# A change to a kernel

A Trainium2 kernel in raw Bass. Each change is traced through the code before it is run; then its result is given, and at the end why.

## The inputs

From the reference program:

~~~python
D_MODEL = 1024
BATCH = 1
SEQ = 1024
DEPTH = 1
DEC_BATCH = 8
DEC_SEQ = 8
PAST_LEN = 8192
PAGE_SIZE = 128
HEAD_DIM = 64
N_RET_HEADS = 8
N_ATT_HEADS = 8
RET_WIDTH = N_RET_HEADS * HEAD_DIM
ATT_WIDTH = N_ATT_HEADS * HEAD_DIM
MIX_WIDTH = RET_WIDTH + ATT_WIDTH
W_IN_COLS = 4 * RET_WIDTH + 3 * ATT_WIDTH
RET_CHUNK = 128
DIL_PATTERNS = ((128, 1), (512, 4), (2048, 16))
MAX_WINDOW = 2048
ATT_BLOCK = 128
N_BUCKETS = 32
MAX_DISTANCE = 2048
ROPE_BASE = 10000.0
D_FF = -(-8 * D_MODEL // (3 * 256)) * 256
NORM_EPS = 1e-6
GN_EPS = 1e-5
kernel_name = 'hymba_retention_dilated_swa_decoder_step'
_drawn_inputs = setup_inputs
def setup_inputs(seed: int = 0) -> dict:
    key = jax.random.key(seed)
    ks = jax.random.split(key, 20)
    f32 = jnp.float32
    L = min(MAX_WINDOW, PAST_LEN)
    nrm = lambda k, shape, s: jax.random.normal(k, shape, f32) * s
    gain = lambda k, shape: 1.0 + 0.05 * jax.random.normal(k, shape, f32)
    return {
        'x_prompt': nrm(ks[0], (BATCH, SEQ, D_MODEL), 1.0),
        'x_sample': nrm(ks[1], (DEC_BATCH, DEC_SEQ, D_MODEL), 1.0),
        'state_ret': nrm(ks[2], (DEPTH, DEC_BATCH, N_RET_HEADS, HEAD_DIM, HEAD_DIM), 1.0),
        'cache_k_win': nrm(ks[3], (DEPTH, DEC_BATCH, L, N_ATT_HEADS, HEAD_DIM), 1.0),
        'cache_v_win': nrm(ks[4], (DEPTH, DEC_BATCH, L, N_ATT_HEADS, HEAD_DIM), 1.0),
        'rel_bias': nrm(ks[5], (N_BUCKETS, N_ATT_HEADS), 0.5),
        'w_in': nrm(ks[6], (DEPTH, D_MODEL, W_IN_COLS), D_MODEL ** -0.5),
        'g_ret': gain(ks[7], (DEPTH, N_RET_HEADS, HEAD_DIM)),
        'w_out': nrm(ks[8], (DEPTH, MIX_WIDTH, D_MODEL), MIX_WIDTH ** -0.5),
        'g_pre_mix': gain(ks[9], (DEPTH, D_MODEL)),
        'g_post_mix': gain(ks[10], (DEPTH, D_MODEL)),
        'g_pre_ffn': gain(ks[11], (DEPTH, D_MODEL)),
        'g_post_ffn': gain(ks[12], (DEPTH, D_MODEL)),
        'w_gu': nrm(ks[13], (DEPTH, D_MODEL, 2 * D_FF), D_MODEL ** -0.5),
        'w_down': nrm(ks[14], (DEPTH, D_FF, D_MODEL), D_FF ** -0.5),
    }
def setup_inputs(seed=0):
    import zlib
    import numpy as np
    out = dict(_drawn_inputs(seed))
    spreads = {}
    factors = {}
    for name, (base, spread) in spreads.items():
        noise = np.random.default_rng([zlib.crc32(name.encode()), seed]).standard_normal(out[name].shape)
        drawn = base * np.exp(spread * noise) if base else spread * noise
        out[name] = __import__('jax').numpy.asarray(drawn.astype(out[name].dtype))
    for name, factor in factors.items():
        out[name] = (out[name] * factor).astype(out[name].dtype)
    return out
~~~

## The kernel

This version passes the check below. Parts that the changes do not touch are left out, as marked.

~~~python
import numpy as np
from contextlib import ExitStack
import concourse.bass as bass
from concourse import mybir
F32 = mybir.dt.float32
F32R = mybir.dt.float32r
ALU = mybir.AluOpType
ACT = mybir.ActivationFunctionType
AXX = mybir.AxisListType.X
D_MODEL, SEQ, DEC_B, DEC_T, PAST = 1024, 1024, 8, 8, 8192
HD, NH, NPAIR = 64, 8, 4
WID = NH * HD
# ... lines 13 to 17 left out
KT = D_MODEL // 128
PT = SEQ // 128
TT = PT + 1
# ... lines 21 to 36 left out
    rows = np.zeros((N_BUCKETS + 1,) + d.shape, np.float32)
    b = t5_bucket(np.maximum(d, 0))
    for n in range(N_BUCKETS):
        rows[n] = (b == n) & (c > 0)
    rows[N_BUCKETS] = np.where(c > 0, np.log(np.maximum(c, 1)), NEG)
# ... lines 42 to 76 left out
    rows = [16 * p + j for j in range(WIDE)]
    rows += [REST + 16 * (p // 4) + 8 + 2 * (p % 4) + j for j in range(2)]
    rows += [np.where(p < DEC_T, L + p, 10 * L)]
    rows = np.stack(rows)
# ... lines 81 to 99 left out
def known(t, value):
    return isinstance(t, int) and t == value
# ... lines 102 to 107 left out
        sb = lambda n, s: ctx.enter_context(nc.sbuf_tensor(n, s, F32))
        self.A = A
# ... lines 110 to 113 left out
        self.qk_landed, self.vg_landed = ([nc.alloc_semaphore(f"{n}_landed{i}") for i in range(2)] for n in ("qk", "vg"))
# ... lines 115 to 120 left out
    def load_qk(self, eng, z, t, par, rows=128):
        eng.dma_start(self.zr[0:rows, par, 0:2].rearrange("p a h d -> p (a h d)"),
                      z[bass.ds(t * 128, rows), 0:2 * WID]).then_inc(self.qk_landed[par], 16)
    def load_vg(self, eng, z, t, par, rows=128):
        eng.dma_start(self.zr[0:rows, par, 2:4].rearrange("p a h d -> p (a h d)"),
                      z[bass.ds(t * 128, rows), 2 * WID:4 * WID]).then_inc(self.vg_landed[par], 16)
def in_projection(nc, A, z, h_hi, h_lo, ident, kept, tab, ret):
    GROUPS = ZC // WID
    HK = KT // 2
# ... lines 130 to 133 left out
        sb = lambda n, s, d=F32: ctx.enter_context(nc.sbuf_tensor(n, s, d))
        ps = lambda n, s: ctx.enter_context(nc.psum_tensor(n, s, F32))
        sem = lambda n: nc.alloc_semaphore("p1_" + n)
        w_raw = sb("w_raw", [128, 2, HK, WID])
# ... lines 138 to 151 left out
        w_landed = [sem(f"w_landed{i}") for i in range(2)]
# ... lines 153 to 247 left out
                def evacuate(c, t):
                    n = tile_rows(t)
                    act.wait_ge(z_done, TT * c + t + 1)
                    if not isinstance(c, int) or c > 0 or t >= 3:
                        act.wait_ge(z_stored[t % 3], 48 * c + 16 * (t // 3))
                    act.copy(z_out[128 - n:128, t % 3, :], z_ps[t % 3][128 - n:128, :]).then_inc(z_evac, 1)
# ... lines 254 to 282 left out
                def normalise(t):
                    n = tile_rows(t)
                    dve.wait_ge(squared, t + 1)
                    dve.tensor_scalar(stat[0:n, 1, t:t + 1], stat[0:n, 0, t:t + 1], 1.0 / D_MODEL, EPS,
                                      ALU.mult, ALU.add).then_inc(mean_ready, 1)
                    dve.wait_ge(rstd_ready, t + 1)
                    dve.tensor_scalar(xn[0:n, t % 2, :], xt[0:n, t % 2, :], stat[0:n, 2, t:t + 1], None,
                                      ALU.mult).then_inc(xn_ready, 1)
# ... lines 291 to 368 left out
def by(t):
    return t + 2
def diagonal(t4, par):
    return t4[HD * par:HD * par + HD, :, HD * par:HD * par + HD]
class DistanceTables:
    K, KEYS = N_BUCKETS + 1, STILES * 128
    rows = staticmethod(lambda g: 66 if g == 2 else 99)
    def __init__(self, nc, ctx, A, tab, bias_p, bias_s):
        sb = lambda n, s, d=F32: ctx.enter_context(nc.sbuf_tensor(n, s, d))
        sem = lambda n: nc.alloc_semaphore("p0_" + n)
        self.A, self.tab, self.bias_p, self.bias_s = A, tab, bias_p, bias_s
# ... lines 380 to 383 left out
        self.ps = ctx.enter_context(nc.psum_tensor("table_ps", [128, 512], F32))
# ... lines 385 to 387 left out
    def load(self, sp):
        sp.wait_ge(self.ones_set, 1)
        for n in range(3):
            sp.dma_start(self.rel[n * self.K:n * self.K + N_BUCKETS, :], self.A["rel_bias"]).then_inc(self.landed, 16)
        sp.dma_start(self.whose[:, :], self.A["c_whose"]).then_inc(self.landed, 16)
# ... lines 393 to 431 left out
        sb = lambda n, s, d=F32: ctx.enter_context(nc.sbuf_tensor(n, s, d))
        ps = lambda n, s: ctx.enter_context(nc.psum_tensor(n, s, F32))
        sem = lambda n: nc.alloc_semaphore("p2_" + n)
# ... lines 435 to 438 left out
        qT = sb("qT2", [128, NPAIR, 128])
        kT = sb("kT2", [128, 2, NPAIR, 128])
# ... lines 441 to 443 left out
        S = sb("S", [128, 2, NPAIR, 128])
# ... lines 445 to 456 left out
        qk_landed, vg_landed, rope_landed, tab_landed = ret.qk_landed, ret.vg_landed, ret.rope_landed, ret.tab_landed
# ... lines 458 to 487 left out
                def store(t, par, rows=128):
                    sp.wait_ge(mix_ready, by(t))
                    sp.dma_start(mix[bass.ds(t * 128, rows), 0:WID], mixr[0:rows, par, :]).then_inc(mix_stored[par], 16)
# ... lines 491 to 495 left out
                def step(t, par):
                    if not known(t, PT - 1):
                        sp.wait_ge(qk_ready, by(t))
                        ret.load_qk(sp, z, t + 2, par, NS if known(t, SAMPLE - 2) else 128)
                    if not known(t, 0):
                        store(t - 1, 1 - par)
                        ret.load_vg(sp, z, t + 1, 1 - par, NS if known(t, SAMPLE - 1) else 128)
# ... lines 503 to 560 left out
                def step(t, par, i=0):
                    decayed_keys(t, 128, kdec)
                    cosine(t + 1, 1 - par, next_lap(t, i))
                    decayed_state(t, par)
                    if not known(t, 0):
                        gain(t - 1)
                        late(t - 1)
# ... lines 568 to 597 left out
                def step(t, par, i=0):
                    evacuate(t, 128)
                    if not known(t, 0):
                        square(t - 1)
                    swish_gate(t, par, lap(t, par, i))
# ... lines 603 to 776 left out
                    mm.then_inc(update_done, 1)
def load_pair(eng, z, q_n, k_n, qk_landed, p):
# ... lines 779 to 952 stand in the diff
    eng.dma_start(K[:, par, WIDE:WIDE + 2, :].rearrange("p j c -> p (j c)"), rest(rows)).then_inc(landed[par], 16)
    eng.dma_start(K[0:DEC_T, par, STILES - 1, :], z[bass.ds(SEQ + b * DEC_T, DEC_T), 5 * WID:6 * WID]).then_inc(landed[par], 16)
def load_values(eng, A, z, V, landed, b, g):
    rows = window(A["cache_v_win"], b)
    if g < 2:
        eng.dma_start(V[:, 4 * g:4 * g + 4, :].rearrange("p j c -> p (j c)"), wide(rows, 4 * g, 4)).then_inc(landed[g], 16)
    else:
        eng.dma_start(V[:, WIDE:WIDE + 2, :].rearrange("p j c -> p (j c)"), rest(rows)).then_inc(landed[g], 16)
        eng.dma_start(V[0:DEC_T, STILES - 1, :], z[bass.ds(SEQ + b * DEC_T, DEC_T), 6 * WID:7 * WID]).then_inc(landed[g], 16)
# ... lines 962 to 967 left out
def sample_attention(nc, A, z, mix, bias_s, ident, K, V, K_landed, V_landed, ahead):
    RING, C, GROUPS = 4, NH * DEC_T, 3
    KEYS = STILES * 128
# ... lines 971 to 981 left out
    with ExitStack() as ctx:
        sb = lambda n, s, d=F32: ctx.enter_context(nc.sbuf_tensor(n, s, d))
        ps = lambda n, s: ctx.enter_context(nc.psum_tensor(n, s, F32))
        sem = lambda n: nc.alloc_semaphore("p4_" + n)
        K_hi, K_lo = (sb(n, [128, NPAIR, STILES, 128], F32R) for n in ("K_hi", "K_lo"))
        V_hi, V_lo = (sb(n, [128, STILES, WID], F32R) for n in ("V_hi", "V_lo"))
        q_n, q_b = sb("q_n4", [NS, WID]), sb("q_b", [128, 2, NPAIR, DEC_T])
# ... lines 989 to 991 left out
        E, P_T = sb("E4", [128, KEYS]), sb("P_T4", [128, STILES, 2, C], F32R)
        mins, least = sb("mins", [128, GROUPS]), sb("least4", [128, 1])
        total, share = sb("total4", [128, 1]), sb("share4", [128, 1])
        own, sum_t = sb("own", [128, WID]), sb("sum_t", [128, 128])
        O, out = sb("O4", [128, WID]), sb("out4", [DEC_T, WID])
        T_ps = [ps(f"T4_ps{i}", [128, 4, 128]) for i in range(RING)]
        S_ps = [ps(f"S4_ps{i}", [128, 512]) for i in range(GROUPS)]
        O_ps = ps("O_ps4", [128, WID])
# ... lines 1000 to 1011 left out
        with nc.Block() as block:
# ... lines 1013 to 1022 left out
                def store(b):
                    sp.wait_ge(out_ready, by(b))
                    sp.dma_start(mix[bass.ds(SEQ + b * DEC_T, DEC_T), WID:2 * WID], out[:, :]).then_inc(stored, 16)
# ... lines 1026 to 1089 left out
                def exp(b):
                    act.wait_ge(least_ready, b + 1)
                    act.wait_ge(share_ready, by(b - 1))
                    act.activation(E[:, :], E[:, :], ACT.Exp, bias=least[:, 0:1], scale=-1.0,
                                   accum_out=total[:, 0:1]).then_inc(P_ready, 1)
# ... lines 1095 to 1104 left out
                def evacuate(b):
                    act.wait_ge(sum_done, by(b))
                    act.wait_ge(stored, 16 * b + 16)
                    act.copy(out[:, :], O_ps[0:DEC_T, :]).then_inc(out_ready, 1)
# ... lines 1109 to 1198 left out
            def _(pe):
                pe.sem_inc(V_done, GROUPS)
                pe.sem_inc(sum_done, 1)
                def free(b, i):
                    if not known(b, 0) or i >= RING:
                        pe.wait_ge(lo_ready, entry(b, i) - RING + 1)
# ... lines 1205 to 1273 left out
                for p in range(NPAIR):
                    mm = pe.transpose(O_ps[:, NS * p:NS * p + NS], q_n[:, 128 * p:128 * p + 128], ident[0:NS, 0:NS])
                mm.then_inc(q_turned, 1)
                pe.wait_ge(q_ready, 2)
# ... lines 1278 to 1284 stand in the diff
        ps = lambda n, s: ctx.enter_context(nc.psum_tensor(n, s, F32))
# ... lines 1286 to 1291 stand in the diff
        g_post, g_rows, gT = sb("g_post", [128, D_MODEL]), sb("g_rows5", [KT, 128]), sb("gT5", [128, KT])
        stat, mhalf = sb("stat5", [128, 6]), sb("mhalf5", [128, 1])
        m_ps = [ps(f"m5_ps{i}", [128, HK, 128]) for i in range(2)]
        x_ps = [ps(f"x5_ps{i}", [128, HK, 128]) for i in range(2)]
        y_ps = [ps(f"y5_ps{i}", [128, D_MODEL]) for i in range(2)]
        m_landed, x_landed, xm_stored = ([sem(f"{n}{i}") for i in range(2)] for n in ("m_landed", "x_landed", "xm_stored"))
# ... lines 1298 to 1300 left out
        (m_turned, m_hi_ready, m_lo_ready, y_done, y_squared, y_mean, y_rstd, y_ready, xm_ready, xm_squared, xm_mean,
         xm_rstd, xn_ready, x_turned, hg_ready, hi_ready, lo_ready) = map(
            sem, ("m_turned", "m_hi_ready", "m_lo_ready", "y_done", "y_squared", "y_mean", "y_rstd", "y_ready", "xm_ready",
                  "xm_squared", "xm_mean", "xm_rstd", "xn_ready", "x_turned", "hg_ready", "hi_ready", "lo_ready"))
# ... lines 1305 to 1324 stand in the diff
                    sp.wait_ge(xm_ready, by(t))
                    sp.dma_start(x_mid[bass.ds(t * 128, rows), :], xm[0:rows, par, :]).then_inc(xm_stored[par], 16)
                x_p = A["x_prompt"][0]
                sp.dma_start(g_rows[:, :], A["g_pre_ffn"][0].rearrange("(k p) -> k p", p=128)).then_inc(g_landed, 16)
                load(0, 0, x_p[0:128, :])
                for k in range(HK, KT):
                    sp.wait_ge(w_lo_ready, k - HK + 1)
# ... lines 1332 to 1341 stand in the diff
                store(S, 0, NS)
                sp.wait_ge(xm_stored[0], 80)
                sp.wait_ge(xm_stored[1], 64)
            @block.gpsimd
            def _(pool):
# ... lines 1347 to 1351 left out
                def residual(t, par, i=0):
# ... lines 1353 to 1362 left out
                def low(t, n=128):
                    for q in range(2):
                        pool.wait_ge(hi_ready, half(t, q))
# ... lines 1366 to 1379 stand in the diff
                for s in (m_hi_ready, y_squared, xm_squared):
                    act.sem_inc(s, 1)
                act.sem_inc(hi_ready, 2)
                def mix_high(t, par):
                    act.wait_ge(m_turned, by(t))
# ... lines 1385 to 1391 stand in the diff
                    act.wait_ge(xm_ready, by(t - 1))
                    act.activation(y[:, :], y_ps[par][:, :], ACT.Square, accum_out=stat[:, 0:1]).then_inc(y_squared, 1)
# ... lines 1394 to 1397 left out
                def high(t, n=128):
                    for q in range(2):
                        act.wait_ge(hg_ready, half(t, q))
                        act.copy(h_hi[:, HK * q:HK * q + HK, bass.ds(t * 128, n)], hg[:, q, :, 0:n]).then_inc(hi_ready, 1)
                def step(t, par, i=0):
                    if not known(t, S):
                        mix_high(t + 1, 1 - par)
                    square_y(t, par)
                    if not known(t, 0):
                        high(t - 1)
                    square_x(t, par)
# ... lines 1409 to 1416 left out
            def _(dve):
                for s in (m_lo_ready, y_mean, y_ready, xm_mean, xn_ready):
                    dve.sem_inc(s, 1)
                dve.sem_inc(hg_ready, 2)
                def mix_low(t, par):
# ... lines 1422 to 1428 stand in the diff
                    dve.tensor_scalar(stat[:, 1:2], stat[:, 0:1], 1.0 / D_MODEL, EPS, ALU.mult, ALU.add).then_inc(y_mean, 1)
                    dve.wait_ge(y_rstd, by(t))
                    dve.scalar_tensor_tensor(y[:, :], y_ps[par][:, :], stat[:, 2:3], g_post[:, :], ALU.mult, ALU.mult).then_inc(y_ready, 1)
# ... lines 1432 to 1442 left out
                def step(t, par, i=0):
                    if not known(t, S):
                        mix_low(t + 1, 1 - par)
                    scale_y(t, par)
                    if not known(t, 0):
                        gain(t - 1)
                    scale_x(t, par)
# ... lines 1450 to 1461 left out
            def _(pe):
                for s in (m_turned, y_done):
                    pe.sem_inc(s, 1)
                pe.sem_inc(x_turned, 2)
# ... lines 1466 to 1472 stand in the diff
                    pe.wait_ge(m_lo_ready, by(t))
                    pe.wait_ge(y_ready, by(t - 2)) if (not isinstance(t, int) or t >= 2) else None
# ... lines 1475 to 1482 left out
                def turn_x(t):
                    pe.wait_ge(xn_ready, by(t))
                    for q in range(2):
                        pe.wait_ge(hg_ready, half(t - 1, q))
                        for k in range(HK):
                            c = (HK * q + k) * 128
                            mm = pe.transpose(x_ps[q][:, k, :], xn[:, c:c + 128], ident[:, :])
# ... lines 1490 to 1504 stand in the diff
    HK, SUB, GROUP_D = KT // 2, 2, 2 * TT
    GROUPS = D_FF // (128 * SUB)
    CHUNKS = ((0, 364), (364, 362), (726, 362))
    UNITS = SUB * len(CHUNKS)
# ... lines 1509 to 1511 left out
    rows = lambda t: slice(128 - tile_rows(t), 128)
    whole = lambda t: 4 + GROUP_D * (GROUPS - 1) + 2 * t + 2
    with ExitStack() as ctx:
        sb = lambda n, s, d=F32: ctx.enter_context(nc.sbuf_tensor(n, s, d))
        ps = lambda n, s: ctx.enter_context(nc.psum_tensor(n, s, F32))
        sem = lambda n: nc.alloc_semaphore("p6_" + n)
# ... lines 1518 to 1698 left out
                def scale(t):
                    dve.wait_ge(rstd_ready, t + 1)
                    dve.scalar_tensor_tensor(acc[rows(t), t, :], acc[rows(t), t, :], stat[rows(t), 2, t:t + 1],
                                             g_post[rows(t), :], ALU.mult, ALU.mult).then_inc(scaled, 1)
# ... lines 1703 to 1771 left out
OUTPUTS = {
    "y_prompt": (1, SEQ, D_MODEL), "y_sample": (DEC_B, DEC_T, D_MODEL),
    "state_p": (1, 1, NH, HD, HD), "k_prompt": (1, 1, SEQ, NH, HD), "v_prompt": (1, 1, SEQ, NH, HD),
    "state_s": (1, DEC_B, NH, HD, HD), "ks_sample": (1, DEC_B, L, NH, HD), "vs_sample": (1, DEC_B, L, NH, HD),
}
# ... lines 1777 to 1786 stand in the diff
                in_projection(nc, A, z, h_hi, h_lo, ident, kept, tab, ret)
        sems = lambda name, n: [nc.alloc_semaphore(f"{name}{i}") for i in range(n)]
        qk_landed, padded = nc.alloc_semaphore("qk_landed"), nc.alloc_semaphore("padded")
        K_landed, V_landed, w_landed = sems("K_landed", 2), sems("V_landed", 3), sems("w_landed", KT // 2)
        with_2_3, with_2_4, with_3_4, with_4_5 = ExitStack(), ExitStack(), ExitStack(), ExitStack()
        hold = lambda life, side, name, shape, dtype=F32: life.enter_context(nc.sbuf_tensor(name, shape, dtype, side=side))
        bias_s = hold(with_2_4, "right", "bias_s", [128, STILES * 128])
        bias_p = hold(with_2_3, "left", "bias_p", [128, NH, SEQ])
        q_n, k_n = (hold(with_2_3, "left", n, [128, PT, 128]) for n in ("q_n", "k_n"))
        retention(nc, A, z, mix, ident, ret, A["state_p"][0, 0], A["state_s"][0], tab, bias_p, bias_s,
                  lambda sp: load_pair(sp, z, q_n, k_n, qk_landed, 0))
        K, V = hold(with_3_4, "right", "K", [128, 2, STILES, WID]), hold(with_3_4, "right", "V", [128, STILES, WID])
        def clear_padding(pool):
            for pad in (K[:, 0, STILES - 1, :], K[:, 1, STILES - 1, :], V[:, STILES - 1, :]):
                pool.memset(pad, 0.0).then_inc(padded, 1)
        def load_first_window(sp):
            sp.wait_ge(padded, 3)
# ... lines 1804 to 1810 stand in the diff
        load_w_out = lambda sp: [load_out_piece(sp, A, w_raw, w_landed, k) for k in range(KT // 2)]
        sample_attention(nc, A, z, mix, bias_s, ident, K, V, K_landed, V_landed, load_w_out)
        with_3_4.close()
# ... lines 1814 to 1820 stand in the diff
    import concourse.bacc as bacc
# ... lines 1822 to 1825 left out
    A = {n: nc.dram_tensor(n, a.shape, mybir.dt.from_np(a.dtype), kind="ExternalInput").ap() for n, a in arrays.items()}
    for n, shape in OUTPUTS.items():
        A[n] = nc.dram_tensor(n, shape, F32, kind="ExternalOutput").ap()
# ... lines 1829 to 1831 left out
~~~

## The check

Each version is built for the chip and then run in the instruction-level simulator with its race detector on. The run must end, and the outputs must be finite and agree with the reference within bounds. A version can fail by a data race, a semaphore race, a deadlock, NaN or inf, wrong values, a read of memory that it has not written, or a refusal by the build. The simulator fills memory that was never written with NaN and refuses most reads of bytes that still belong to an earlier tile.

## Change 1, to the kernel above

~~~diff
--- before.py
+++ after.py
@@ -779,174 +779,239 @@
     rows = z[0:SEQ, :].rearrange("(t p) c -> p t c", p=128)
     for n, dst in enumerate((q_n, k_n)):
         eng.dma_start(dst[:, :, :], rows[:, :, bass.ds((4 + n) * WID + p * 128, 128)]).then_inc(qk_landed, 16)
-def prompt_attention(nc, A, z, mix, bias, ident, q_n, k_n, qk_landed, clear, ahead):
-    UNITS = 2 * PT
-    at = lambda p, u: UNITS * p + u + 3
+class Region:
+    def __init__(self, nc, lo, hi):
+        self.nc, self.next, self.hi = nc, lo, hi
+    def __call__(self, name, shape, dtype=F32):
+        here = self.next
+        self.next += 4 * int(np.prod(shape[1:]))
+        assert self.next <= self.hi, name
+        return self.nc.alloc_sbuf_tensor_at(name, shape, dtype, offset=here)
+def prompt_attention(nc, A, z, mix_t, bias, ident, q_n, k_n, qk_landed, clear, ahead, spare):
+    UNITS, LAST = NPAIR * PT, NPAIR * PT - 1
+    RING, PER_PAIR = 3, 28
+    pair, tile = (lambda g: g // PT), (lambda g: g % PT)
+    parts = lambda g: 1 if tile(g) < 4 else 2
+    def turn_at(g, r, i):
+        p, t = pair(g), tile(g)
+        n = 4 + PER_PAIR * p + (2 * t if t < 4 else 8 + 4 * (t - 4)) + r * parts(g) + i
+        return n + 4 if t == PT - 1 and p < NPAIR - 1 else n
+    def prep_at(p, i):
+        return i if p == 0 else 4 + PER_PAIR * (p - 1) + 20 + i
+    on_act = lambda n: n % RING == RING - 1
+    act_count = lambda n: (n + 1) // RING
+    dve_count = lambda n: n + 1 - (n + 1) // RING
     with ExitStack() as ctx:
         sb = lambda n, s, d=F32: ctx.enter_context(nc.sbuf_tensor(n, s, d))
         ps = lambda n, s: ctx.enter_context(nc.psum_tensor(n, s, F32))
         sem = lambda n: nc.alloc_semaphore("p3_" + n)
-        v_all = sb("v_all", [128, PT, WID])
-        qT, kT = sb("qT", [128, SEQ]), sb("kT", [128, 2, SEQ])
-        S, P_T = sb("S3", [128, 2, SEQ]), sb("P_T", [128, 2, PT, 128])
-        O = sb("O", [128, PT, 128])
-        least, total, share = (sb(n, [128, UNITS]) for n in ("least", "total", "share"))
-        S_ps = [ps(f"S_ps{i}", [128, SEQ]) for i in range(2)]
-        T_ps = [ps(f"T_ps{i}", [128, 4, 128]) for i in range(2)]
-        O_ps, prep_ps = ps("O_ps", [128, 128]), ps("prep_ps", [128, 4, 128])
-        v_landed, prep_done, prep_ready = sem("v_landed"), sem("prep_done"), sem("prep_ready")
-        zeros_set, N_ready = sem("zeros_set"), sem("N_ready")
-        S_done, E_ready, P_ready, T_done, PT_low, PT_high, share_ready, V_done, O_ready = map(
-            sem, ("S_done", "E_ready", "P_ready", "T_done", "PT_low", "PT_high", "share_ready", "V_done", "O_ready"))
-        O_stored = sem("O_stored")
-        high = lambda p, u: PT * p + (u - PT) + 3
+        S, O_T = spare("S3", [128, 2, 2, SEQ]), spare("O_T", [128, 2, SEQ])
+        diag, rep = spare("diag", [128, 2, 2, 128]), spare("rep", [128, 256])
+        v_n = sb("v_n", [128, 2, PT, 128])
+        qT, kT = sb("qT", [128, SEQ]), sb("kT", [128, SEQ])
+        P_T = sb("P_T", [128, 2, 2, PT, 256])
+        least, total = (sb(n, [128, UNITS, 2]) for n in ("least", "total"))
+        ones = sb("ones", [128, HD])
+        S_ps = [ps(f"S_ps{r}", [128, SEQ]) for r in range(2)]
+        T_ps = [ps(f"T_ps{i}", [128, 4, 128]) for i in range(RING)]
+        O_ps = ps("O_ps", [128, 2, 256])
+        v_landed = [sem(f"v_landed{i}") for i in range(2)]
+        (act_evac, dve_evac, ones_set, S_done, E_ready, P_ready, T_done, diag_ready, rep_ready,
+         V_done, O_ready, O_stored) = map(
+            sem, ("act_evac", "dve_evac", "ones_set", "S_done", "E_ready", "P_ready", "T_done", "diag_ready",
+                  "rep_ready", "V_done", "O_ready", "O_stored"))
         with nc.Block() as block:
             @block.sync
             def _(sp):
                 rows = z[0:SEQ, :].rearrange("(t p) c -> p t c", p=128)
                 def load_values(p):
-                    sp.dma_start(v_all[:, :, bass.ds(p * 128, 128)],
-                                 rows[:, :, bass.ds(6 * WID + p * 128, 128)]).then_inc(v_landed, 16)
-                def store(p):
-                    sp.wait_ge(O_ready, at(p, UNITS - 1))
-                    sp.dma_start(mix[0:SEQ, bass.ds(WID + p * 128, 128)].rearrange("(t p) c -> p t c", p=128),
-                                 O[:, :, :]).then_inc(O_stored, 16)
+                    if p >= 2:
+                        sp.wait_ge(V_done, 4 * (p - 1))
+                    sp.dma_start(v_n[:, p % 2], rows[:, :, 6 * WID + p * 128:6 * WID + p * 128 + 128]).then_inc(v_landed[p % 2], 16)
                 load_values(0)
+                load_values(1)
                 ahead(sp)
-                with sp.Fori(0, NPAIR - 1) as p:
-                    sp.wait_ge(v_landed, 16 * p + 16)
-                    sp.wait_ge(prep_done, 4 * p + 4)
-                    load_pair(sp, z, q_n, k_n, qk_landed, p + 1)
-                    load_values(p + 1)
-                    store(p)
-                store(NPAIR - 1)
+                for p in range(NPAIR):
+                    if p + 1 < NPAIR:
+                        sp.wait_ge(T_done, prep_at(p, 3) + 1)
+                        load_pair(sp, z, q_n, k_n, qk_landed, p + 1)
+                    if 1 <= p < NPAIR - 1:
+                        load_values(p + 1)
+                    sp.wait_ge(O_ready, 4 * p + 4)
+                    sp.dma_start(mix_t[p * 128:p * 128 + 128, 0:SEQ], O_T[:, p % 2]).then_inc(O_stored, 16)
                 sp.wait_ge(O_stored, 16 * NPAIR)
             @block.gpsimd
             def _(pool):
+                pool.memset(ones[:, :], 1.0).then_inc(ones_set, 1)
                 clear(pool)
+                for g in range(UNITS):
+                    for r in range(2):
+                        pool.wait_ge(P_ready, 2 * g + r + 1)
+                        if g >= 2:
+                            pool.wait_ge(V_done, g // 2)
+                        pool.tensor_scalar(diag[:, g % 2, r], ident[:, :], total[:, g, r:r + 1], None,
+                                           ALU.mult).then_inc(diag_ready, 1)
             @block.scalar
             def _(act):
-                for s in (P_ready, PT_high, O_ready):
-                    act.sem_inc(s, 2)
-                act.sem_inc(prep_ready, 1)
-                def exp(p, u):
-                    n = (u // 2 + 1) * 128
-                    act.wait_ge(E_ready, at(p, u))
-                    act.activation(S[:, u % 2, 0:n], S[:, u % 2, 0:n], ACT.Exp, bias=least[:, u:u + 1], scale=-1.0,
-                                   accum_out=total[:, u:u + 1]).then_inc(P_ready, 1)
-                def evacuate(p, u):
-                    nt = u // 2 + 1
-                    if nt > 4:
-                        act.wait_ge(T_done, at(p, u))
-                        act.wait_ge(V_done, at(p, u - 2))
-                        act.copy(P_T[:, u % 2, 4:nt, :], T_ps[1][:, 0:nt - 4, :]).then_inc(PT_high, 1)
-                def scale(p, u):
-                    act.wait_ge(V_done, at(p, u))
-                    act.wait_ge(share_ready, at(p, u))
-                    if u == 0:
-                        act.wait_ge(O_stored, 16 * p)
-                    own = slice(HD * (u % 2), HD * (u % 2) + HD)
-                    act.activation(O[:, u // 2, own], O_ps[:, own], ACT.Copy, scale=share[:, u:u + 1]).then_inc(O_ready, 1)
-                def pair(p):
-                    for g in range(4):
-                        act.wait_ge(prep_done, 4 * p + g + 1)
-                        if g == 0:
-                            act.wait_ge(S_done, at(p - 1, UNITS - 1))
-                        src, cols = prep_ps[:].rearrange("c t p -> c (t p)"), slice(512 * (g % 2), 512 * (g % 2) + 512)
-                        if g < 2:
-                            act.mul(qT[:, cols], src, HD ** -0.5).then_inc(prep_ready, 1)
-                        else:
-                            act.copy(kT[0:HD, 0, cols], src[0:HD, :])
-                            act.copy(kT[HD:128, 1, cols], src[HD:128, :]).then_inc(prep_ready, 1)
-                    for u in range(UNITS + 2):
-                        if u < UNITS:
-                            exp(p, u)
-                        if 1 <= u <= UNITS:
-                            evacuate(p, u - 1)
-                        if u >= 2:
-                            scale(p, u - 2)
-                act.wait_ge(zeros_set, 1)
-                with act.Fori(0, NPAIR) as p:
-                    pair(p)
+                def exp(g, r):
+                    n = (tile(g) + 1) * 128
+                    act.wait_ge(E_ready, 2 * g + r + 1)
+                    act.activation(S[:, g % 2, r, 0:n], S[:, g % 2, r, 0:n], ACT.Exp, bias=least[:, g, r:r + 1], scale=-1.0,
+                                   accum_out=total[:, g, r:r + 1]).then_inc(P_ready, 1)
+                def evacuate(g):
+                    for r in range(2):
+                        for i in range(parts(g)):
+                            if on_act(turn_at(g, r, i)):
+                                n, top = turn_at(g, r, i), min(tile(g) + 1 - 4 * i, 4)
+                                act.wait_ge(T_done, n + 1)
+                                if g >= 4:
+                                    act.wait_ge(V_done, g // 2 - 1)
+                                act.copy(P_T[:, g // 2 % 2, r, 4 * i:4 * i + top, 128 * (g % 2):128 * (g % 2) + 128],
+                                         T_ps[n % RING][:, 0:top, :]).then_inc(act_evac, 1)
+                def prepare(p):
+                    for i in range(4):
+                        if on_act(prep_at(p, i)):
+                            n, cols = prep_at(p, i), slice(512 * (i % 2), 512 * (i % 2) + 512)
+                            act.wait_ge(T_done, n + 1)
+                            if p:
+                                act.wait_ge(S_done, PT * p)
+                            src = T_ps[n % RING][:].rearrange("c t n -> c (t n)")
+                            if i < 2:
+                                act.mul(qT[:, cols], src, HD ** -0.5).then_inc(act_evac, 1)
+                            else:
+                                act.copy(kT[:, cols], src).then_inc(act_evac, 1)
+                prepare(0)
+                exp(0, 0)
+                exp(0, 1)
+                for g in range(UNITS):
+                    if g < LAST:
+                        exp(g + 1, 0)
+                    evacuate(g)
+                    if tile(g) == PT - 2 and pair(g) < NPAIR - 1:
+                        prepare(pair(g) + 1)
+                    if g < LAST:
+                        exp(g + 1, 1)
             @block.vector
             def _(dve):
-                dve.memset(kT[:, :, :], 0.0).then_inc(zeros_set, 1)
-                for s in (N_ready, E_ready, PT_low, share_ready):
-                    dve.sem_inc(s, 2)
-                def scores(p, u):
-                    n = (u // 2 + 1) * 128
-                    dve.wait_ge(S_done, at(p, u))
-                    dve.wait_ge(T_done, at(p, u - 2))
-                    dve.scalar_tensor_tensor(
-                        S[:, u % 2, 0:n], S_ps[u % 2][:, 0:n], -1.0,
-                        bias[:, bass.ds(2 * p + u % 2, 1), SEQ - n:SEQ].rearrange("q h k -> q (h k)"),
-                        ALU.mult, ALU.subtract).then_inc(N_ready, 1)
-                    dve.wait_ge(N_ready, at(p, u))
-                    dve.tensor_reduce(least[:, u:u + 1], S[:, u % 2, 0:n], AXX, ALU.min).then_inc(E_ready, 1)
-                def evacuate(p, u):
-                    nt = min(u // 2 + 1, 4)
-                    dve.wait_ge(T_done, at(p, u))
-                    dve.wait_ge(V_done, at(p, u - 2))
-                    dve.tensor_copy(P_T[:, u % 2, 0:nt, :], T_ps[0][:, 0:nt, :]).then_inc(PT_low, 1)
-                def reciprocal(p, u):
-                    dve.wait_ge(P_ready, at(p, u))
-                    dve.wait_ge(O_ready, at(p, u - 2))
-                    dve.reciprocal(share[:, u:u + 1], total[:, u:u + 1]).then_inc(share_ready, 1)
-                with dve.Fori(0, NPAIR) as p:
-                    for u in range(UNITS + 1):
-                        if u < UNITS:
-                            scores(p, u)
-                        if u >= 1:
-                            evacuate(p, u - 1)
-                            reciprocal(p, u - 1)
+                def scores(g, r):
+                    n, h = (tile(g) + 1) * 128, 2 * pair(g) + r
+                    dve.wait_ge(S_done, g + 1)
+                    if g >= 2:
+                        dve.wait_ge(T_done, turn_at(g - 2, 1, parts(g - 2) - 1) + 1)
+                    dve.tensor_tensor_reduce(S[:, g % 2, r, 0:n], S_ps[r][:, 0:n], bias[:, h, SEQ - n:SEQ], -1.0, 3e38,
+                                             ALU.add, ALU.min, accum_out=least[:, g, r:r + 1]).then_inc(E_ready, 1)
+                def evacuate(g):
+                    for r in range(2):
+                        for i in range(parts(g)):
+                            if not on_act(turn_at(g, r, i)):
+                                n, top = turn_at(g, r, i), min(tile(g) + 1 - 4 * i, 4)
+                                dve.wait_ge(T_done, n + 1)
+                                if g >= 4:
+                                    dve.wait_ge(V_done, g // 2 - 1)
+                                dve.tensor_copy(P_T[:, g // 2 % 2, r, 4 * i:4 * i + top, 128 * (g % 2):128 * (g % 2) + 128],
+                                                T_ps[n % RING][:, 0:top, :]).then_inc(dve_evac, 1)
+                def prepare(p):
+                    for i in range(4):
+                        if not on_act(prep_at(p, i)):
+                            n, cols = prep_at(p, i), slice(512 * (i % 2), 512 * (i % 2) + 512)
+                            dve.wait_ge(T_done, n + 1)
+                            if p:
+                                dve.wait_ge(S_done, PT * p)
+                            src = T_ps[n % RING][:].rearrange("c t n -> c (t n)")
+                            if i < 2:
+                                dve.tensor_scalar(qT[:, cols], src, HD ** -0.5, None, ALU.mult).then_inc(dve_evac, 1)
+                            else:
+                                dve.tensor_copy(kT[:, cols], src).then_inc(dve_evac, 1)
+                def normalise(b):
+                    p = b // 4
+                    dve.wait_ge(V_done, b + 1)
+                    dve.reciprocal(rep[:, :], O_ps[:, 1, :]).then_inc(rep_ready, 1)
+                    dve.wait_ge(rep_ready, b + 1)
+                    if p >= 2:
+                        dve.wait_ge(O_stored, 16 * (p - 1))
+                    dve.tensor_tensor(O_T[:, p % 2, 256 * (b % 4):256 * (b % 4) + 256], O_ps[:, 0, :], rep[:, :],
+                                      ALU.mult).then_inc(O_ready, 1)
+                prepare(0)
+                scores(0, 0)
+                scores(0, 1)
+                for g in range(UNITS):
+                    if g < LAST:
+                        scores(g + 1, 0)
+                        scores(g + 1, 1)
+                    evacuate(g)
+                    if tile(g) == PT - 2 and pair(g) < NPAIR - 1:
+                        prepare(pair(g) + 1)
+                    if g >= 2 and g % 2 == 0:
+                        normalise(g // 2 - 1)
+                normalise(UNITS // 2 - 1)
             @block.tensor
             def _(pe):
-                for s in (S_done, T_done, V_done):
-                    pe.sem_inc(s, 2)
-                def scores(p, u):
-                    n = (u // 2 + 1) * 128
-                    q0 = (u // 2) * 128
-                    pe.wait_ge(E_ready, at(p, u - 2))
+                def free(n):
+                    if n >= RING and on_act(n - RING):
+                        pe.wait_ge(act_evac, act_count(n - RING))
+                    elif n >= RING:
+                        pe.wait_ge(dve_evac, dve_count(n - RING))
+                def prepare(p):
+                    pe.wait_ge(qk_landed, 32 * p + 32)
+                    for i in range(4):
+                        n = prep_at(p, i)
+                        free(n)
+                        for t in range(4):
+                            mm = pe.transpose(T_ps[n % RING][:, t, :], (q_n, k_n)[i // 2][:, 4 * (i % 2) + t, :], ident[:, :])
+                        mm.then_inc(T_done, 1)
+                def scores(g):
+                    p, n, q0 = pair(g), (tile(g) + 1) * 128, tile(g) * 128
+                    if tile(g) == 0:
+                        pe.wait_ge(act_evac, act_count(prep_at(p, 3)))
+                        pe.wait_ge(dve_evac, dve_count(prep_at(p, 3)))
+                    if g:
+                        pe.wait_ge(E_ready, 2 * g)
                     for k in range(0, n, 512):
                         m = min(n, k + 512)
-                        mm = pe.matmul(S_ps[u % 2][:, k:m], qT[:, q0:q0 + 128], kT[:, u % 2, k:m], start=True, stop=True)
+                        for r in range(2):
+                            d = slice(HD * r, HD * r + HD)
+                            mm = pe.matmul(S_ps[r][:, k:m], qT[d, q0:q0 + 128], kT[d, k:m], start=True, stop=True)
                     mm.then_inc(S_done, 1)
-                def turn(p, u):
-                    pe.wait_ge(P_ready, at(p, u))
-                    pe.wait_ge(PT_low, at(p, u - 1))
-                    if u > PT:
-                        pe.wait_ge(PT_high, high(p, u - 1))
-                    for k in range(u // 2 + 1):
-                        mm = pe.transpose(T_ps[k // 4][:, k % 4, :], S[:, u % 2, k * 128:k * 128 + 128], ident[:, :])
-                    mm.then_inc(T_done, 1)
-                def values(p, u):
-                    nt = u // 2 + 1
-                    pe.wait_ge(PT_low, at(p, u))
-                    if u >= PT:
-                        pe.wait_ge(PT_high, high(p, u))
-                    pe.wait_ge(O_ready, at(p, u - 1))
-                    for k in range(nt):
-                        mm = pe.matmul(O_ps[:, :], P_T[:, u % 2, k, :], v_all[:, k, bass.ds(p * 128, 128)],
-                                       start=(k == 0), stop=(k == nt - 1))
+                def turn(g):
+                    for r in range(2):
+                        pe.wait_ge(P_ready, 2 * g + r + 1)
+                        for i in range(parts(g)):
+                            n = turn_at(g, r, i)
+                            free(n)
+                            for k in range(4 * i, min(tile(g) + 1, 4 * i + 4)):
+                                mm = pe.transpose(T_ps[n % RING][:, k % 4, :], S[:, g % 2, r, k * 128:k * 128 + 128], ident[:, :])
+                            mm.then_inc(T_done, 1)
+                def values(b):
+                    p, last = b // 4, 2 * (b % 4) + 1
+                    n = turn_at(2 * b + 1, 1, parts(2 * b + 1) - 1)
+                    pe.wait_ge(act_evac, act_count(n))
+                    pe.wait_ge(dve_evac, dve_count(n))
+                    pe.wait_ge(v_landed[p % 2], 16 * (p // 2) + 16)
+                    pe.wait_ge(diag_ready, 4 * b + 4)
+                    if b:
+                        pe.wait_ge(O_ready, b)
+                    for t in range(2):
+                        for r in range(2):
+                            pe.matmul(O_ps[HD * r:HD * r + HD, 1, 128 * t:128 * t + 128], ones[:, :], diag[:, t, r],
+                                      start=True, stop=True)
+                    for k in range(last + 1):
+                        c = 128 if k == last else 0
+                        for r in range(2):
+                            mm = pe.matmul(O_ps[HD * r:HD * r + HD, 0, c:256], v_n[:, p % 2, k, HD * r:HD * r + HD],
+                                           P_T[:, b % 2, r, k, c:256], start=(k == 0), stop=(k == last))
                     mm.then_inc(V_done, 1)
-                with pe.Fori(0, NPAIR) as p:
-                    pe.wait_ge(qk_landed, 32 * p + 32)
-                    for g in range(4):
-                        pe.wait_ge(prep_ready, 4 * p + g + 1)
-                        for t in range(4):
-                            mm = pe.transpose(prep_ps[:, t, :], (q_n, k_n)[g // 2][:, 4 * (g % 2) + t, :], ident[:, :])
-                        mm.then_inc(prep_done, 1)
-                    pe.wait_ge(prep_ready, 4 * p + 5)
-                    scores(p, 0)
-                    scores(p, 1)
-                    pe.wait_ge(v_landed, 16 * p + 16)
-                    for u in range(UNITS + 1):
-                        if u + 2 < UNITS:
-                            scores(p, u + 2)
-                        if u < UNITS:
-                            turn(p, u)
-                        if u >= 1:
-                            values(p, u - 1)
+                pe.wait_ge(ones_set, 1)
+                prepare(0)
+                scores(0)
+                for g in range(UNITS):
+                    if g < LAST:
+                        scores(g + 1)
+                    if g >= 2 and g % 2 == 0:
+                        values(g // 2 - 1)
+                    turn(g)
+                    if tile(g) == PT - 2 and pair(g) < NPAIR - 1:
+                        prepare(pair(g) + 1)
+                values(UNITS // 2 - 1)
 def load_keys(eng, A, z, K, landed, b, par):
     rows = window(A["cache_k_win"], b)
     eng.dma_start(K[:, par, 0:WIDE, :].rearrange("p j c -> p (j c)"), wide(rows, 0, WIDE)).then_inc(landed[par], 16)
@@ -1278,7 +1343,7 @@
                 over_sequences(pe, step)
 def load_out_piece(eng, A, w_raw, w_landed, k):
     eng.dma_start(w_raw[:, k % (KT // 2), :], A["w_out"][0, k * 128:k * 128 + 128, :]).then_inc(w_landed[k % (KT // 2)], 16)
-def out_projection(nc, A, mix, x_mid, h_hi, h_lo, ident, w_raw, w_landed):
+def out_projection(nc, A, mix, mix_t, x_mid, h_hi, h_lo, ident, w_raw, w_landed):
     HK = KT // 2
     with ExitStack() as ctx:
         sb = lambda n, s, d=F32: ctx.enter_context(nc.sbuf_tensor(n, s, d))
@@ -1286,6 +1351,7 @@
         sem = lambda n: nc.alloc_semaphore("p5_" + n)
         w_hi, w_lo = sb("wo_hi", [128, KT, D_MODEL], F32R), sb("wo_lo", [128, KT, D_MODEL], F32R)
         m_n, x_n = sb("m_n", [128, 2, D_MODEL]), sb("x_n", [128, 2, D_MODEL])
+        m_T = m_n[:, :, WID:].rearrange("c s (p n) -> c s p n", p=NPAIR)
         m_hi, m_lo = sb("m_hi", [128, 2, KT, 128], F32R), sb("m_lo", [128, 2, KT, 128], F32R)
         y, xm, xn = sb("y5", [128, D_MODEL]), sb("xm", [128, 2, D_MODEL]), sb("xn5", [128, D_MODEL])
         hg = sb("hg5", [128, 2, HK, 128])
@@ -1305,20 +1371,24 @@
         half = lambda t, q: 2 * t + q + 3
         S = PT
         def over_tiles(eng, step):
-            step(0, 0)
-            step(1, 1)
-            with eng.Fori(1, PT // 2) as i:
-                for par in range(2):
-                    step(2 * i + par, par, i)
-            step(S, 0)
+            for t in range(TT):
+                step(t, t % 2, t // 2)
         with nc.Block() as block:
             @block.sync
             def _(sp):
                 def load(t, par, x_rows, rows=128):
-                    if not isinstance(t, int) or t >= 2:
+                    if t >= 2:
                         sp.wait_ge(m_turned, by(t - 2))
-                    sp.dma_start(m_n[0:rows, par, :], mix[bass.ds(t * 128, rows), :]).then_inc(m_landed[par], 16)
-                    if not isinstance(t, int) or t >= 2:
+                    if t == S:
+                        sp.wait_ge(m_lo_ready, by(t - 2))
+                        sp.dma_start(m_n[0:rows, par, :], mix[t * 128:t * 128 + rows, :]).then_inc(m_landed[par], 16)
+                    else:
+                        sp.dma_start(m_n[:, par, 0:WID], mix[t * 128:t * 128 + 128, 0:WID]).then_inc(m_landed[par], 16)
+                        if t >= 2:
+                            sp.wait_ge(m_lo_ready, by(t - 2))
+                        sp.dma_start(m_T[:, par], mix_t[:, t * 128:t * 128 + 128].rearrange("(p c) n -> c p n", c=128)
+                                     ).then_inc(m_landed[par], 16)
+                    if t >= 2:
                         sp.wait_ge(xm_ready, by(t - 2))
                     sp.dma_start(x_n[0:rows, par, :], x_rows).then_inc(x_landed[par], 16)
                 def store(t, par, rows=128):
@@ -1332,10 +1402,9 @@
                     load_out_piece(sp, A, w_raw, w_landed, k)
                 sp.dma_start(g_post[:, :], A["g_post_mix"][0].partition_broadcast(128)).then_inc(g_post_landed, 16)
                 load(1, 1, x_p[128:256, :])
-                with sp.Fori(0, PT // 2 - 1) as i:
-                    for par in range(2):
-                        load(2 * i + 2 + par, par, x_p[bass.ds(i * 256 + 256 + 128 * par, 128), :])
-                        store(2 * i + par, par)
+                for t in range(2, PT):
+                    load(t, t % 2, x_p[t * 128:t * 128 + 128, :])
+                    store(t - 2, t % 2)
                 load(S, 0, A["x_sample"].rearrange("b t d -> (b t) d"), NS)
                 store(PT - 2, 0)
                 store(PT - 1, 1)
@@ -1366,14 +1435,9 @@
                         cut = (slice(None), slice(HK * q, HK * q + HK), bass.ds(t * 128, n))
                         pool.tensor_tensor(h_lo[cut], hg[:, q, :, 0:n], h_hi[cut].bitcast(F32), ALU.subtract).then_inc(lo_ready, 1)
                 residual(0, 0)
-                residual(1, 1)
-                low(0)
-                with pool.Fori(1, PT // 2) as i:
-                    for par in range(2):
-                        residual(2 * i + par, par, i)
-                        low(2 * i + par - 1)
-                residual(S, 0)
-                low(S - 1)
+                for t in range(1, TT):
+                    residual(t, t % 2, t // 2)
+                    low(t - 1)
                 low(S, NS)
             @block.scalar
             def _(act):
@@ -1385,7 +1449,8 @@
                     if not isinstance(t, int) or t >= 2:
                         act.wait_ge(y_done, by(t - 2))
                     for q in range(2):
-                        x = act.copy(m_hi[:, par, HK * q:HK * q + HK, :], m_ps[q][:, :, :])
+                        src = m_T[:, par] if q and t < S else m_ps[q][:, :, :]
+                        x = act.copy(m_hi[:, par, HK * q:HK * q + HK, :], src)
                     x.then_inc(m_hi_ready, 1)
                 def square_y(t, par):
                     act.wait_ge(y_done, by(t))
@@ -1422,7 +1487,8 @@
                     dve.wait_ge(m_hi_ready, by(t))
                     for q in range(2):
                         cut = (slice(None), par, slice(HK * q, HK * q + HK))
-                        x = dve.tensor_tensor(m_lo[cut], m_ps[q][:, :, :], m_hi[cut].bitcast(F32), ALU.subtract)
+                        src = m_T[:, par] if q and t < S else m_ps[q][:, :, :]
+                        x = dve.tensor_tensor(m_lo[cut], src, m_hi[cut].bitcast(F32), ALU.subtract)
                     x.then_inc(m_lo_ready, 1)
                 def scale_y(t, par):
                     dve.wait_ge(y_squared, by(t))
@@ -1466,7 +1532,7 @@
                 def turn_mix(t, par, lap):
                     pe.wait_ge(m_landed[par], lap)
                     pe.wait_ge(m_lo_ready, by(t - 1))
-                    for k in range(KT):
+                    for k in range(KT if t == S else HK):
                         mm = pe.transpose(m_ps[k // HK][:, k % HK, :], m_n[:, par, 128 * k:128 * k + 128], ident[:, :])
                     mm.then_inc(m_turned, 1)
                 def project(t, par):
@@ -1490,15 +1556,14 @@
                         mm.then_inc(x_turned, 1)
                 def step(t, par, i=0):
                     if not known(t, S):
-                        lap = 16 if known(t, 0) else 32 if known(t, 1) else 16 * i + 16 + 16 * par
-                        turn_mix(t + 1, 1 - par, lap)
+                        turn_mix(t + 1, 1 - par, 32 * ((t + 1) // 2) + (16 if t + 1 == S else 32))
                     project(t, par)
                     if not known(t, 0):
                         turn_x(t - 1)
                 pe.wait_ge(g_landed, 16)
                 pe.transpose(x_ps[0][:, 0, 0:KT], g_rows[:, :], ident[0:KT, 0:KT]).then_inc(g_turned, 1)
                 pe.wait_ge(g_ready, 1)
-                turn_mix(0, 0, 16)
+                turn_mix(0, 0, 32)
                 over_tiles(pe, step)
                 turn_x(S)
 def ffn(nc, A, z, x_mid, h_hi, h_lo, kept):
@@ -1777,10 +1842,13 @@
 def hymba_layer(nc, A):
     scratch = lambda n, s: nc.dram_tensor(n, s, F32, kind="Internal").ap()
     z, mix = scratch("z_scratch", [NTOK, ZC]), scratch("mix_scratch", [NTOK, D_MODEL])
+    mix_t = scratch("mix_t_scratch", [WID, SEQ])
     x_mid, tab = scratch("x_mid_scratch", [NTOK, D_MODEL]), scratch("tab_scratch", [NH, TAB_ROWS, TABW])
     kept = nc.alloc_semaphore("kept")
     with nc.sbuf_tensor("ident", [128, 128], F32) as ident, ExitStack() as for_retention:
+        spare_from = nc.sbuf_base
         ret = RetentionInputs(nc, for_retention, A)
+        spare_to = nc.sbuf_base
         with nc.cleanup_on_exit():
             with nc.sbuf_tensor("h_hi", [128, KT, NTOK], F32R) as h_hi, \
                  nc.sbuf_tensor("h_lo", [128, KT, NTOK], F32R) as h_lo:
@@ -1804,7 +1872,8 @@
             load_keys(sp, A, z, K, K_landed, 0, 0)
             for g in range(3):
                 load_values(sp, A, z, V, V_landed, 0, g)
-        prompt_attention(nc, A, z, mix, bias_p, ident, q_n, k_n, qk_landed, clear_padding, load_first_window)
+        prompt_attention(nc, A, z, mix_t, bias_p, ident, q_n, k_n, qk_landed, clear_padding, load_first_window,
+                         Region(nc, spare_from, spare_to))
         with_2_3.close()
         for_retention.close()
         w_raw = hold(with_4_5, "left", "wo_raw", [128, KT // 2, D_MODEL])
@@ -1814,7 +1883,7 @@
         with_2_4.close()
         with nc.sbuf_tensor("h2_hi", [128, KT, NTOK], F32R, side="right") as h_hi, \
              nc.sbuf_tensor("h2_lo", [128, KT, NTOK], F32R, side="right") as h_lo:
-            out_projection(nc, A, mix, x_mid, h_hi, h_lo, ident, w_raw, w_landed)
+            out_projection(nc, A, mix, mix_t, x_mid, h_hi, h_lo, ident, w_raw, w_landed)
             with_4_5.close()
             ffn(nc, A, z, x_mid, h_hi, h_lo, kept)
 def kernel(**inputs):
~~~

### Trace

1. Diff in order.
- `Region`: places SBUF tensors at fixed offsets.
- `prompt_attention`: rewritten over 32 steps `g`, both heads per step. `S3`, `O_T`, `diag`, `rep` go in `spare`. New `v_n`, `ones`, and a larger `P_T`; PSUM `S_ps`×2, `T_ps`×3, `O_ps`. New semaphores `act_evac`, `dve_evac`, `ones_set`, `diag_ready`, `rep_ready`, `v_landed[2]`; `O_stored` is reused. The store goes to `mix_t`.
- `out_projection`: prompt attention columns come from `mix_t` through `m_T`, with 32 counts per tile on `m_landed[par]`. Loops are unrolled, and `turn_mix` turns HK blocks except at S.
- `hymba_layer`: adds `mix_t`, `spare_from/to`, and the new arguments.

2. Space. New ordinary bytes: v_n 8192, qT and kT 8192, P_T 2·2·8·256·4 = 32768, least/total 512, ones 256, giving 49920. Old: 16384+4096+8192+8192+8192+4096+192 = 49344. Growth is 576 bytes. The region needs 16384+8192+2048+1024 = 27648. `zr` alone gives 16384, and the other `RetentionInputs` tensors are left out, so the assert is undecided. PSUM: 4+3+1 = 8 banks, the same count as before.

3. Do the turn numbers match PE's issue order? prepare(0) takes 0..3. Tiles 0..3 take 4..11, tile 4 12..15, tile 5 16..19, tile 6 20..23. prepare(1) is 4+20+i = 24..27, and tile 7 is 24+4 = 28..31. Pair 1 starts at 32. Pair 3 tile 7 takes 108..111 with no shift. PE calls `prepare` after `turn` at tile 6, so they agree. `act_count(n) = (n+1)//3` counts the n with remainder 2, and `dve_count` counts the others. `free(3)` waits `dve_evac >= 1`, which entry 0 gives.

4. qT/kT reuse. prepare(1) evacuations wait `S_done >= 8`; PE issues scores(7) at g=6 before turn(6) and prepare(1), so this can be met. scores(8) waits the counts of entry 27. q_n/k_n are reloaded after `T_done >= 4`, then 28, then 56: each is that pair's fourth preparation. `qk_landed` is waited at 32, 64, 96, 128, with each load issued after the previous total was consumed.

5. Can the engines block? At g=0 PE scores(1) needs `E_ready 2`, which DVE gives before its loop. Turn(0) needs exps 0,0 and 0,1, both before ACT's loop. At g=4 turn entry 15 needs entry 12, evacuated by DVE after scores(5), whose matmuls PE issued first. At g=6 values(2) needs O_ready 2, from normalise(1) at DVE g=4, and diag_ready 12, from P_ready up to step 5. At g=31 no further scores are issued, and the last values(15) follows turn(31). SP's store 0 waits O_ready 4 (g=8), well before prepare(2) at g=14 needs pair 2. No cycle appears.

6. Score buffers. `S[g%2]` is rewritten after the last transpose of g-2. S_ps is rewritten after `E_ready 2g`. The two heads use row tiles 0..63 and 64..127, and always different banks: S_ps[0] against S_ps[1]. The Trainium skill's PSUM page forbids different row tiles in one bank at once, and here each bank has only one row tile.

7. Sign and operands of `tensor_tensor_reduce(..., -1.0, 3e38, ALU.add, ALU.min)`: one PSUM and one SBUF input. Read as (score+bias)·-1 with a running minimum, it equals the old `-score - bias`. The builder's exact meaning is not printed.

8. Does sharing O_ps's one bank break accumulation? The sum matmuls to slot 1 are single start/stop groups. k=0 then starts slot 0 in the same quadrants, clearing bits but not data. Head 0 writes partitions 0..63 and head 1 64..127, so interleaving touches disjoint quadrants. The last k writes only columns 128..255; the even tile has no such key block. Values are right: ones^T·diag gives total[q] on each row.

9. Reuse of P_T, diag and v_n. Evacuate(4) waits V_done 1, i.e. values(0), the user of that half. Pool at g=2 waits V_done 1, also values(0). load_values(2) waits V_done 4 and load_values(3) waits V_done 8. `v_landed` is split by parity, and its second load follows consumption of the first. All ordered.

10. O_T. Pair p writes half p%2. Store p is issued after `O_ready 4p+4`, each with `.then_inc(O_stored, 16)`. The writer at p=2 has `dve.wait_ge(O_stored, 16 * (p - 1))`, so 16. Which increments can meet it? Store 0 is issued at O_ready 4 and store 1 at O_ready 8. SP between them waits T_done 28, V_done 4 and O_ready 8, none of which follows from store 0 finishing. normalise(8) runs after O_ready 8, so store 1 can already be in flight. Sixteen counts may then be some from store 0 and some from store 1.

11. Does issue on one queue close this? The skill's DMA page says completion is not FIFO per issuing engine, and that two DMAs in flight sharing a semaphore can fill each other's count; it wants one semaphore per slot in flight. So `>= 16` does not prove that store 0 has read O_T[:,0], which normalise(8) overwrites. At p=3 the wait is 32, and stores 0, 1 and 2 may all be in flight. Only the final wait, 64, is a full total. The removed version waited `O_stored >= 16*p` before writing each pair's single buffer, which made its stores serial. Other two-slot streams here use `mix_stored[par]` and `xm_stored[par]`.

12. Normalise otherwise: `rep` is fenced by `rep_ready`, and O_ps is rewritten only after `O_ready b`.

13. Output projection. Even tiles 0,2,4,6 give 128 counts and S gives 16, so 144; `32*4+16` = 144. Tile 1 waits 32, tile 2 waits 64. The first DMA of tile t waits m_turned(t-2), itself after the full count. The m_T overwrite waits `m_lo_ready by(t-2)`, which follows the ACT copy. `m_T` holds channel c on partitions, matching k tile HK+p. At S the lower 64 rows are new and the rest hold tile 6's finite data. xm_stored totals 80 and 64 remain. `residual` now gets i=4 at S; its body is left out.

14. Handover: `mix_t` is fully stored before the block ends (wait 64), and prompt rows of `mix` are read only in columns 0:WID. Spare bytes are first written after the retention block.

15. Weighing: the counts, rings and layout close. The one open fault is `O_stored`: unordered increments of stores 0 and 1 can meet the wait for 16, and again at 32. The overwrite of O_T is its consequence, so the semaphore race should be reported first. Residual doubt lies in the unprinted region size and in how the detector treats stores issued from one queue. The forecast is a semaphore race on `O_stored`.

Verdict before the run: it fails with a semaphore race (chance of passing: 23 in 100).

### Result

The version passed the check. It also gave the right result on a Trainium2 chip.

## Why change 1 passed

A near version failed with a data race:

~~~text
PsumBankConflict: PSUM bank conflict (core 0): DVE READ(O_ps) and the earlier PE WRITE(O_ps) both use PSUM bank 7, partitions 0-31, and nothing orders them: the earlier instruction is PE instruction #1966 and engine DVE is only synchronized with PE instructions through #1961.
Prior Instruction I-3632 :  PE Matmult wait:S[p3_rep_ready]>=1 out=[dt.float32@O_ps_set+256:[[512, 64], [1, 128]]] in=[dt.float32@diag_2591_set:[[512, 128], [1, 128]], dt.float32@ones_set:[[64, 128], [1, 64]]] start_tensor_calc=True stop_tensor_calc=True tile_size=(128, 64) tile_position=(0, 0) 
[cut]
~~~

From that version to this one (the hunks that bear on the fault; 3 others are left out):

~~~diff
--- before.py
+++ after.py
@@ -925,8 +925,7 @@
                 def normalise(b):
                     p = b // 4
-                    dve.wait_ge(rep_done, 2 * b + 2)
+                    dve.wait_ge(V_done, b + 1)
                     dve.reciprocal(rep[:, :], O_ps[:, 1, :]).then_inc(rep_ready, 1)
                     dve.wait_ge(rep_ready, b + 1)
-                    dve.wait_ge(V_done, b + 1)
                     if p >= 2:
                         dve.wait_ge(O_stored, 16 * (p - 1))
@@ -983,12 +982,4 @@
                                 mm = pe.transpose(T_ps[n % RING][:, k % 4, :], S[:, g % 2, r, k * 128:k * 128 + 128], ident[:, :])
                             mm.then_inc(T_done, 1)
-                def shares(g):
-                    pe.wait_ge(diag_ready, 2 * g + 2)
-                    if g >= 2:
-                        pe.wait_ge(rep_ready, g // 2)
-                    for r in range(2):
-                        mm = pe.matmul(O_ps[HD * r:HD * r + HD, 1, 128 * (g % 2):128 * (g % 2) + 128], ones[:, :], diag[:, g % 2, r],
-                                       start=True, stop=True)
-                    mm.then_inc(rep_done, 1)
                 def values(b):
                     p, last = b // 4, 2 * (b % 4) + 1
@@ -997,6 +988,11 @@
                     pe.wait_ge(dve_evac, dve_count(n))
                     pe.wait_ge(v_landed[p % 2], 16 * (p // 2) + 16)
+                    pe.wait_ge(diag_ready, 4 * b + 4)
                     if b:
                         pe.wait_ge(O_ready, b)
+                    for t in range(2):
+                        for r in range(2):
+                            pe.matmul(O_ps[HD * r:HD * r + HD, 1, 128 * t:128 * t + 128], ones[:, :], diag[:, t, r],
+                                      start=True, stop=True)
                     for k in range(last + 1):
                         c = 128 if k == last else 0
@@ -1011,6 +1007,4 @@
                     if g < LAST:
                         scores(g + 1)
-                    if g:
-                        shares(g - 1)
                     if g >= 2 and g % 2 == 0:
                         values(g // 2 - 1)
~~~

The rule is a skill page's: two engines may not use one PSUM bank × quadrant at once, even at disjoint columns. `O_ps` is one bank, holding the output in slot 0 and the row sums in slot 1.

In the near version, the only wait in `shares(g)` on DVE's reads of `O_ps` was the one for `rep_ready`, which shows that the reciprocal has read slot 1. The message prints that wait, `rep_ready>=1`, on a matmul into `O_ps_set+256`, so it is `shares(2)`. `normalise(0)` still had its `tensor_tensor` read of `O_ps[:, 0, :]` to do. PE was at #1966 and DVE synchronized only through #1961. The message does not name the DVE instruction, but the code leaves only that read: the reciprocal of `normalise(0)` comes before `rep_ready` reaches 1, and `normalise(1)` first waits for `rep_done` at 4, which covers `shares(2)`.

Here the sums sit inside `values(b)`, behind `pe.wait_ge(O_ready, b)`, which that `tensor_tensor` increments. DVE starts with `dve.wait_ge(V_done, b + 1)`. The two engines therefore alternate on the bank.

The shared `O_stored` holds as well. `load_values(2)` follows store 0 on SP, and `values(8)` waits `v_landed[0]` at 32 before `normalise(8)` can run. Both DMAs have 128 outermost partitions, so k = 16 on the same rings. The DMA page says that an increment lands after every earlier write of its engine, so store 0 is complete. `load_values(3)` and `v_landed[1]` do the same for store 1. How the race detector credits this is not shown.

The trace in hindsight. Steps 10 and 11 went wrong. Step 10 listed SP's waits between the stores and said that "none of which follows from store 0 finishing". Of `O_ready` 8 that is false: `normalise(7)` needs `values(7)`, which PE issues after `prepare(2)` has waited `qk_landed` at 96, and `load_pair(2)` is issued after store 0 on SP; so the conclusion that the sixteen counts may be a mixture of the two stores is false too. The step never followed what must land before `normalise(8)`: `dve.wait_ge(V_done, b + 1)` needs `values(8)`, which waits `v_landed[p % 2]` at `16 * (p // 2) + 16` = 32. That load is issued after store 0. Step 11 used the page's warning that completion is not FIFO, whose example is a k = 1 DMA after a k = 16 one. It omitted the same paragraph's strongly ordered increment, which covers equal k = 16 transfers. Its claim that stores 0, 1 and 2 may all be in flight at the wait for 32 is false: `values(12)` needs `load_values(3)`, issued after store 1. Step 15 repeats both errors as its one open fault, so its forecast is false too.

Step 12 did state the line that guards the bank, "O_ps is rewritten only after `O_ready b`", but step 8 looked only at accumulation bits and not at DVE's reads of the same bank. The near version's fault is absent here.

To carry over. When two stores share a semaphore, follow the waits leading to the overwriting instruction: a later load issued on the same queue with k = 16, fully waited for, can prove the earlier store done. When PE and DVE share a PSUM bank × quadrant, free it on DVE's last read there, not on its read of one slot, unless DVE's remaining reads wait for PE's write.
